# A change to a kernel

A Trainium2 kernel in Tile for eight cores. Each change is traced through the code before it is run; then its result is given, and at the end why.

## The inputs

From the reference program:

~~~python
D_MODEL = 1024
BATCH = 1
SEQ = 512
DEPTH = 2
CHUNK = 64
Q_BLOCK = 128
HEAD_DIM = 64
A_HEADS = 4
A_V_DIM = 2 * HEAD_DIM
B_HEADS = 8
B_KV_HEADS = 2
B_GROUP = B_HEADS // B_KV_HEADS
WINDOW = 128
W_CHUNKS = WINDOW // CHUNK
BAND = (W_CHUNKS + 1) * CHUNK
C_HEADS = 8
IDX_HEADS = 4
IDX_DIM = 32
TOPK_MAX = 256
NUM_BUCKETS = 32
MAX_DISTANCE = 1024
REL_HEADS = A_HEADS + B_HEADS + C_HEADS
N_BRANCH = 3
BRANCH_WIDTH = 512
N_GROUPS = 4
EXPERTS_PER_GROUP = 4
N_EXPERTS = N_GROUPS * EXPERTS_PER_GROUP
TOP_E = 2
EXPERT_FF = 256
EPS = 1e-6
NEG = -1e30
COL_SIZES = (A_HEADS * 2 * HEAD_DIM, A_HEADS * 2 * HEAD_DIM, A_HEADS * A_V_DIM,
             B_HEADS * HEAD_DIM, B_KV_HEADS * HEAD_DIM, B_KV_HEADS * HEAD_DIM,
             C_HEADS * HEAD_DIM, HEAD_DIM, HEAD_DIM,
             IDX_HEADS * IDX_DIM, IDX_DIM, IDX_HEADS)
IN_COLS = sum(COL_SIZES)
kernel_name = 'hybrid_chunk_causal_block'
_drawn_inputs = setup_float32
def setup_float32(seed: int = 0) -> dict:
    key = jax.random.key(0)
    ks = jax.random.split(key, 20)
    def nrm(k, shape, scale):
        return jax.random.normal(k, shape, jnp.float32) * scale
    return {
        'x': nrm(ks[0], (BATCH, SEQ, D_MODEL), 1.0),
        'rel_bias': nrm(ks[1], (NUM_BUCKETS, REL_HEADS), 0.5),
        'norm_mix_g': 1.0 + nrm(ks[2], (DEPTH, D_MODEL), 0.05),
        'w_in': nrm(ks[3], (DEPTH, D_MODEL, IN_COLS), D_MODEL ** -0.5),
        'qk_norm_g': 1.0 + nrm(ks[4], (DEPTH, N_BRANCH, 2, HEAD_DIM), 0.05),
        'diff_lambda': nrm(ks[5], (DEPTH, 4, HEAD_DIM), 0.1),
        'diff_subln_g': 1.0 + nrm(ks[6], (DEPTH, A_V_DIM), 0.05),
        'sinks': nrm(ks[7], (DEPTH, B_HEADS), 0.5),
        'w_branch': nrm(ks[8], (DEPTH, N_BRANCH, BRANCH_WIDTH, D_MODEL), BRANCH_WIDTH ** -0.5),
        'w_gate': nrm(ks[9], (DEPTH, D_MODEL, N_BRANCH * D_MODEL), D_MODEL ** -0.5),
        'b_gate': nrm(ks[10], (DEPTH, N_BRANCH * D_MODEL), 0.02),
        'w_out': nrm(ks[11], (DEPTH, D_MODEL, D_MODEL), D_MODEL ** -0.5),
        'norm_ffn_g': 1.0 + nrm(ks[12], (DEPTH, D_MODEL), 0.05),
        'w_router_group': nrm(ks[13], (DEPTH, D_MODEL, N_GROUPS), D_MODEL ** -0.5),
        'b_router_group': nrm(ks[14], (DEPTH, N_GROUPS), 0.01),
        'w_router_expert': nrm(ks[15], (DEPTH, D_MODEL, N_EXPERTS), D_MODEL ** -0.5),
        'b_router_expert': nrm(ks[16], (DEPTH, N_EXPERTS), 0.01),
        'w_ff_gate': nrm(ks[17], (DEPTH, N_EXPERTS, D_MODEL, EXPERT_FF), D_MODEL ** -0.5),
        'w_ff_up': nrm(ks[18], (DEPTH, N_EXPERTS, D_MODEL, EXPERT_FF), D_MODEL ** -0.5),
        'w_ff_down': nrm(ks[19], (DEPTH, N_EXPERTS, EXPERT_FF, D_MODEL), EXPERT_FF ** -0.5),
    }
def setup_float32(seed=0):
    import zlib
    import numpy as np
    out = dict(_drawn_inputs(seed))
    spreads = {}
    factors = {'sinks': 8.0, 'b_gate': 2.763, 'b_router_group': 3.116, 'b_router_expert': 3.148}
    for name, (base, spread) in spreads.items():
        noise = np.random.default_rng([zlib.crc32(name.encode()), seed]).standard_normal(out[name].shape)
        drawn = base * np.exp(spread * noise) if base else spread * noise
        out[name] = __import__('jax').numpy.asarray(drawn.astype(out[name].dtype))
    for name, factor in factors.items():
        out[name] = (out[name] * factor).astype(out[name].dtype)
    return out
def setup_inputs():
    return {k: jnp.asarray(v).astype(jnp.bfloat16) for k, v in setup_float32(0).items()}
~~~

## The kernel

This version passes the check below. Parts that the changes do not touch are left out, as marked.

~~~python
import math
import ml_dtypes
import numpy as np
import concourse.bass as bass
from concourse import mybir
A = mybir.ActivationFunctionType
O = mybir.AluOpType
X = mybir.AxisListType.X
F32 = mybir.dt.float32
F16 = mybir.dt.float16
BF = mybir.dt.bfloat16
G8 = [list(range(8))]
EPS = 1e-6
NEG = -1e30
AX8 = ("core_a", "core_b", "hbm")
def input_shard_spec():
    return {
        "x": (None, AX8, None),
        "w_branch": (None, None, None, AX8),
        "w_ff_gate": (None, AX8, None, None),
        "w_ff_up": (None, AX8, None, None),
        "w_ff_down": (None, AX8, None, None),
    }
def _bucket(rel):
    n = np.abs(rel)
    nf = np.maximum(n, 1).astype(np.float32)
    large = 8 + (np.log(nf / np.float32(8)).astype(np.float32) / np.float32(math.log(1024 / 8)) * np.float32(8)).astype(np.int32)
    large = np.minimum(large, 15)
    return np.where(rel > 0, 16, 0) + np.where(n < 8, n, large)
# ... lines 30 to 42 left out
    cb = np.concatenate([i128, np.full((128, 128), 1 / 1024), bd, rev, dup, np.full((128, 128), 1 / 128)], 1).astype(bf)
# ... lines 44 to 60 left out
def kernel(tc, ins, outs):
    nc = tc.nc
    from contextlib import ExitStack
    with ExitStack() as es:
        _body(tc, nc, ins, outs, es)
def _body(tc, nc, ins, outs, es):
    from contextlib import contextmanager
    ET = mybir.EngineType
# ... lines 69 to 76 left out
    tab = nc.dram_tensor("k_tab", [20, 1024], BF)
# ... lines 78 to 82 left out
    def ps(shape, dt=F32, tag="ps"):
        per = 2048 // (2 if dt in (F16, BF) else 4)
        t = pp.tile([128, per], dt, name=tag, tag=tag, bufs=4)
        n = 1
        for s in shape[1:]:
            n *= s
        v = t[0:shape[0], 0:n]
        if len(shape) == 3:
            v = v.rearrange("p (a b) -> p a b", a=shape[1])
        return v
    mm = nc.tensor.matmul
    V = nc.vector
    S = nc.scalar
    Pl = nc.gpsimd
    SP = nc.sync
    LNSET = "natural_log_exp_and_others"
    EXSET = "exp_and_others"
    def after(dma, ins_):
        tc.add_manual_dep(
            dma.ins, ins_.ins.name,
            mybir.DependencyInfo(mybir.DependencyClass.Sync, mybir.DependencyReason.DATA), reason="load order",
        )
    TAGS = {
# ... lines 106 to 111 left out
    def T(shape, dt, name, bufs=1):
        tag, bufs = TAGS.get(name, (name, bufs))
        return ap_.tile(shape, dt, name=name, tag=tag, bufs=bufs)
# ... lines 115 to 117 left out
    prm = cp.tile([16, 128], BF, name="prm")
    SP.dma_start(out=prm[:], in_=ins["norm_mix_g"][:, :].rearrange("l (k p) -> (l k) p", p=128))
    cb = cp.tile([128, 896], BF, name="cb")
    SP.dma_start(out=cb[:, 0:256], in_=cbd[:, 0:256])
    ident = cb[:, 0:128]
# ... lines 123 to 126 left out
    o128 = cb[:, 768:896]
    prm2 = cp.tile([32, 128], BF, name="prm2")
    qkr = ins["qk_norm_g"][:, :, :, :].rearrange("l b t d -> (l b t) d")
    W = [{}, {}]
    def load_s2(l):
        W[l]["s2"] = wp.tile([128, 8, 292], BF, name="ws2", tag="ws2")
        wi = ins["w_in"][l].rearrange("(k p) c -> p k c", p=128)
        return SP.dma_start(out=W[l]["s2"][:], in_=wi[:, :, 2816:3108])
    def load_s1(l):
        W[l]["s1"] = wp.tile([128, 8, 256], BF, name="ws1", tag="ws1")
        wi = ins["w_in"][l].rearrange("(k p) c -> p k c", p=128)
        return SP.dma_start(out=W[l]["s1"][:], in_=wi[:, :, 2048:2304])
    def load_kv(l, half, i0=0, i1=4):
        if half == 0 and i0 == 0:
            W[l]["kv"] = wp.tile([128, 8, 1024], BF, name="wkv", tag="w16")
        wi = ins["w_in"][l].rearrange("(k p) c -> p k c", p=128)
        first = None
        for i in range(i0, i1):
            d = SP.dma_start(
                out=W[l]["kv"][:, 2 * i:2 * i + 2, half * 512:half * 512 + 512],
                in_=wi[:, 2 * i:2 * i + 2, 512 + half * 512:1024 + half * 512],
            )
            first = first or d
        return first
    def load_q(l):
        W[l]["q"] = wp.tile([128, 8, 512], BF, name="wq", tag="wq")
        wi = ins["w_in"][l].rearrange("(k p) c -> p k c", p=128)
        for i in range(4):
            SP.dma_start(out=W[l]["q"][:, 2 * i:2 * i + 2, :], in_=wi[:, 2 * i:2 * i + 2, 0:512])
    def load_qt(l):
        W[l]["qt"] = wp.tile([128, 8, 128], BF, name="wqt", tag="wqt")
        return SP.dma_start(
            out=W[l]["qt"][:],
            in_=ins["w_in"][l, :, bass.ds(pid * 128 + (pid // 4) * 256 + 1536, 128)].rearrange("(k p) c -> p k c", p=128),
        )
    def load_g(l, n):
        w = W[l]
        if n == 0:
            w["g"] = wp.tile([128, 8, 3, 128], BF, name="wg", tag="wg")
        return SP.dma_start(
            out=w["g"][:, :, n, :],
            in_=ins["w_gate"][l, :, bass.ds(pid * 128 + n * 1024, 128)].rearrange("(k p) c -> p k c", p=128),
        )
    def load_b(l):
        w = W[l]
        w["b"] = wp.tile([128, 12, 128], BF, name="wb", tag="wb")
        first = None
        for n in range(3):
            d = SP.dma_start(out=w["b"][:, 4 * n:4 * n + 4, :], in_=ins["w_branch"][l, n].rearrange("(t p) c -> p t c", p=128))
            first = first or d
        return first
    def load_gb(l):
        first = load_g(l, 0)
        load_g(l, 1)
        load_g(l, 2)
        load_b(l)
        return first
    def load_o(l, i0=0, i1=8):
        if i0 == 0:
            W[l]["o"] = wp.tile([128, 8, 1024], BF, name="wo", tag="wo")
        first = None
        for i in range(i0, i1):
            d = SP.dma_start(out=W[l]["o"][:, i, :], in_=ins["w_out"][l, i * 128:(i + 1) * 128, :])
            first = first or d
        return first
    def load_ffe(l, e):
        w = W[l]
        if e == 0:
            w["fg"] = wp.tile([128, 2, 8, 256], BF, name="wfg", tag="wfg", bufs=1)
            w["fu"] = wp.tile([128, 2, 8, 256], BF, name="wfu", tag="wfu", bufs=1)
# ... lines 197 to 205 left out
    def load_fd(l):
        w = W[l]
        w["fd"] = wp.tile([128, 4, 1024], BF, name="wfd", tag="wfd", bufs=1)
        first = None
        for e in range(2):
            for f in range(2):
                d = SP.dma_start(out=w["fd"][:, 2 * e + f, :], in_=ins["w_ff_down"][l, e, f * 128:(f + 1) * 128, :])
                first = first or d
        return first
    def load_ff(l):
        load_ffe(l, 0)
        load_ffe(l, 1)
        load_fd(l)
# ... lines 219 to 221 left out
    mkh = cp.tile([128, 256], BF, name="mkh")
    jd = cp.tile([128, 256], F32, name="jd")
    rb = cp.tile([32, 20], BF, name="rb")
    oh = T([32, 1024], BF, "oh")
    ch = cp.tile([128, 192], F16, name="ch")
    mka = cp.tile([128, 704], BF, name="mka")
# ... lines 228 to 230 left out
    snk = cp.tile([128, 2, 4], BF, name="snk")
    bgt = cp.tile([128, 2, 3], BF, name="bgt")
    wr = cp.tile([128, 2, 8, 20], BF, name="wr")
    rbias = cp.tile([64, 2, 20], BF, name="rbias")
    selt = cp.tile([16, 256], F16, name="selt")
# ... lines 236 to 249 left out
    def mid_constants():
        Pl.dma_start(out=mka[:], in_=mkd[bass.ds(pid, 1), 0:704].to_broadcast([128, 704]))
        Pl.dma_start(out=ch[:], in_=chd[:, :])
        Pl.dma_start(out=lpt[:], in_=ins["diff_lambda"][:, :, :].rearrange("l f d -> (l f d)").unsqueeze(0).to_broadcast([128, 512]))
        for a in range(2):
            Pl.dma_start(
                out=snk[a * 64:(a + 1) * 64],
                in_=ins["sinks"][:, a::2].unsqueeze(0).to_broadcast([64, 2, 4]),
            )
        for l in range(2):
            for n in range(3):
                Pl.dma_start(
                    out=bgt[:, l, n:n + 1],
                    in_=ins["b_gate"][l:l + 1, bass.ds(pid * 128 + n * 1024, 128)].rearrange("o p -> p o"),
                )
    def late_constants():
        SP.dma_start(out=selt[:], in_=seld[:, bass.ds(pid * 256, 256)])
        for l in range(2):
            SP.dma_start(out=wr[:, l, :, 0:4], in_=ins["w_router_group"][l].rearrange("(k p) c -> p k c", p=128))
            SP.dma_start(out=wr[:, l, :, 4:20], in_=ins["w_router_expert"][l].rearrange("(k p) c -> p k c", p=128))
            SP.dma_start(out=rbias[:, l, 0:4], in_=ins["b_router_group"][l:l + 1, :].to_broadcast([64, 4]))
            SP.dma_start(out=rbias[:, l, 4:20], in_=ins["b_router_expert"][l:l + 1, :].to_broadcast([64, 16]))
    epst = cp.tile([128, 1], F32, name="epst")
    V.memset(epst[:], EPS)
    qbd = cp.tile([128, 12, 128], F16, name="qbd")
    V.memset(qbd[:], 0.0)
    kall = cp.tile([128, 10, 7, 64], F16, name="kall")
    vball = cp.tile([64, 10, 256], F16, name="vball")
    V.memset(kall[:, 0:2], 0.0)
    V.memset(vball[:, 0:2], 0.0)
    gl16 = cp.tile([64, 16], F32, name="gl16")
    el16 = cp.tile([64, 16], F32, name="el16")
    rep1 = cp.tile([64, 8], F32, name="rep1")
    rep2 = cp.tile([64, 8], F32, name="rep2")
    for t in (gl16, el16, rep1, rep2):
        V.memset(t[:], NEG)
    xT = cp.tile([128, 8, 64], F32, name="xT")
    pt = ps([128, 8, 64], BF)
    for k in range(8):
        nc.tensor.transpose(pt[:, k, :], xin[:, k * 128:(k + 1) * 128], ident[0:64, 0:64])
    V.tensor_copy(xT[:], pt)
    pc = cp.tile([128, 48], F32, name="pc")
    pt2 = ps([128, 16], BF)
    nc.tensor.transpose(pt2, prm[:], ident[0:16, 0:16])
    V.tensor_copy(pc[:, 0:16], pt2)
    def gq(l, b, t):
        i = 34 + (l * 3 + b) * 2 + t
        return pc[:, i:i + 1]
    lam_init = [0.8 - 0.6 * math.exp(-0.3 * l) for l in range(2)]
    def gains_setup():
        pt3 = ps([128, 32], BF)
        nc.tensor.transpose(pt3, prm2[:], ident[0:32, 0:32])
        V.tensor_copy(pc[:, 16:48], pt3)
        V.tensor_scalar(pc[:, 46:48], pc[:, 46:48], 0.125, None, O.mult)
        pcq = pc[:, 34:46].rearrange("p (a t) -> p a t", t=2)
        V.tensor_scalar(pcq[:, :, 0], pcq[:, :, 0], 0.125, None, O.mult)
        for l in range(2):
            V.tensor_scalar(pc[:, 32 + l:33 + l], pc[:, 32 + l:33 + l], 1.0 - lam_init[l], None, O.mult)
    sA = cp.tile([128, 2], F32, name="sA")
    nsnk = cp.tile([128, 2, 4], F32, name="nsnk")
    hb = cp.tile([128, 2, 3], F32, name="hb")
    wrf = cp.tile([128, 2, 8, 20], F32, name="wrf")
    bA = cp.tile([128, 4, 512], BF, name="bA")
    bC = cp.tile([128, 4, 512], BF, name="bC")
    bB = cp.tile([128, 4, 192], BF, name="bB")
    def bias_table():
        tsb = T([20, 1024], BF, "tsb")
        for j in range(2):
            p = ps([20, 512])
            mm(p, rb[:], oh[:, j * 512:(j + 1) * 512], start=True, stop=True)
            S.activation(tsb[:, j * 512:(j + 1) * 512], p, A.Copy)
        return SP.dma_start(out=tab[:, :], in_=tsb[:])
    def win(h0, t0, hstep, n):
        base = tab[h0:h0 + 1, bass.ds(t0, 256)]
        return bass.AP(base.tensor, base.offset, [[1, 64], [hstep * 1024, 4], [1, n]])
    def load_bias(which):
        first = None
        for a in range(2):
            sl = slice(a * 64, (a + 1) * 64)
            if which == 0:
                d = SP.dma_start(out=bA[sl], in_=win(0, 448 - pid * 64, 1, 512))
            elif which == 1:
                d = SP.dma_start(out=bB[sl], in_=win(4 + a, 320, 2, 192))
            else:
                d = SP.dma_start(out=bC[sl], in_=win(12 + a, 448 - pid * 64, 2, 512))
            first = first or d
        return first
    lps = cp.tile([128, 2, 2], F32, name="lps")
    lpe = cp.tile([128, 2, 2], F32, name="lpe")
    def lam_sums():
        lpv = lpt[:].rearrange("p (l f t d) -> p l f t d", l=2, f=2, t=2)
        lpp = T([128, 4, 64], F32, "rl")
        V.tensor_tensor(lpp[:].rearrange("p (l f) d -> p l f d", l=2), lpv[:, :, :, 0, :], lpv[:, :, :, 1, :], O.mult)
        V.tensor_reduce(lps[:].rearrange("p l f -> p (l f)"), lpp[:], X, O.add)
    def lam_diff():
        V.memset(sA[:], 1.0)
        for l in range(2):
            V.tensor_tensor(sA[64:128, l:l + 1], lpe[64:128, l, 1:2], lpe[64:128, l, 0:1], O.subtract)
        for l in range(2):
            V.tensor_scalar(sA[64:128, l:l + 1], sA[64:128, l:l + 1], -lam_init[l], None, O.add)
        V.tensor_scalar(nsnk[:], snk[:], -1.0, None, O.mult)
    def rstd_of(out, p, scale=1.0):
        n = p.shape[0]
        S.activation(out, p, A.Ln, bias=epst[0:n], scale=scale)
        S.activation(out, out, A.Exp, scale=-0.5)
    class Norm:
        def __init__(self, gi, hname):
            self.gi = gi
            self.sq = T([128, 8, 64], BF, "sq")
            self.xg = T([128, 8, 64], F32, "xg")
            self.p = ps([128, 64])
            self.hname = hname
        def piece(self, a, b):
            S.activation(self.sq[:, a:b], xT[:, a:b], A.Square)
            for k in range(a, b):
                mm(self.p, o1024, self.sq[:, k, :], start=(k == 0), stop=(k == 7))
            V.tensor_tensor(
                self.xg[:, a:b], xT[:, a:b],
                pc[:, self.gi + a:self.gi + b].unsqueeze(2).to_broadcast([128, b - a, 64]), O.mult,
            )
        def finish(self):
            r = T([128, 64], F32, "nr")
            rstd_of(r[:], self.p)
            self.h = T([128, 8, 64], F16, self.hname)
            for a in (0, 4):
                self.last = V.tensor_tensor(
                    self.h[:, a:a + 4], self.xg[:, a:a + 4], r[:].unsqueeze(1).to_broadcast([128, 4, 64]), O.mult
                )
            return self.h
    @contextmanager
    def coll(sems, souts, stream=None):
        with tc.collective(replica_groups=G8, shared_outs=souts, sems=sems, stream=stream) as cc:
            yield cc
# ... lines 383 to 385 left out
    for l in range(2):
# ... lines 387 to 392 left out
        with coll(6, [kix[:], kall[:, 2:10], vball[:, 2:10], vall[:], hall[:], qrv[:]]) as cc:
# ... lines 394 to 400 left out
            kis = T([128, 64], F16, "kis")
            kis_i = S.activation(kis[:], kpi, A.Copy)
            i0 = cc.remote_dma_broadcast_einops(kix[:], kis[:], remote_sem=cc.sems[0], repeat="R p f -> S p R f")
            cc.wait_inc(cc.sems[0], i0, acquire=[kix[:]])
            def hall_send():
                i4 = cc.remote_dma_broadcast_einops(
                    hall[:].rearrange("p r t c -> p r (t c)"), h[:].rearrange("p t c -> p (t c)"),
                    remote_sem=cc.sems[4], repeat="R p f -> S p R f",
                )
                cc.wait_inc(cc.sems[4], i4, acquire=[hall[:]])
            hall_send()
            if l == 0:
                after(load_s1(0), kis_i)
                load_qt(0)
                mid_constants()
            qi = ps([128, 64])
            for k in range(8):
                mm(qi, w["s2"][:, k, 128:256], h[:, k, :], start=(k == 0), stop=(k == 7))
            qis = T([128, 64], F16, "qis")
            S.activation(qis[:], qi, A.Copy)
            wi_ = ps([128, 4])
            for a in range(2):
                for k in range(8):
                    mm(wi_[a * 64:(a + 1) * 64], h[:, k, :], w["s2"][:, k, 288:292], start=(k == 0), stop=(k == 7))
            wis = T([128, 4], F32, "wis")
            wis_i = V.tensor_copy(wis[:], wi_)
            if l == 0:
                gains_setup()
                bias_table()
                load_q(0)
                load_bias(0)
            def q_proj(b):
                p = ps([128, 4, 64])
                for t in range(4):
                    for k in range(8):
                        mm(p[:, t, :], w["q"][:, k, t * 128:(t + 1) * 128], h[:, k, :], start=(k == 0), stop=(k == 7))
                qsq = T([128, 4, 64], BF, "qsq", 2)
                S.activation(qsq[:], p, A.Square)
                return p, qsq
            def q_rstd(qsq):
                sp = ps([128, 4, 64])
                mm(sp, bd64, qsq[:], start=True, stop=True)
                qr = T([128, 4, 64], F32, "qr", 2)
                rstd_of(qr[:], sp)
                return qr
            def q_scale(b, p, qr, a):
                sl = slice(a * 64, (a + 1) * 64)
                V.scalar_tensor_tensor(
                    qbd[sl, b * 4:(b + 1) * 4, sl], p[sl], gq(l, b, 0)[sl], qr[sl], O.mult, O.mult
                )
            qtp = {}
            def qt_mm(k0, k1):
                if k0 == 0:
                    qtp[0] = ps([128, 512])
                for k in range(k0, k1):
                    mm(qtp[0], w["qt"][:, k, :], hall[:, :, k, :], start=(k == 0), stop=(k == 7))
            def qt_send():
                p = qtp[0]
                qsq = T([128, 512], BF, "qsqt")
                S.activation(qsq[:], p, A.Square)
                sp = ps([128, 512])
                mm(sp, bd64, qsq[:], start=True, stop=True)
                qr = T([128, 512], F32, "qrt")
                rstd_of(qr[:], sp)
                qs = T([128, 512], F16, "qst")
                gc = pc[:, 46 + l:47 + l]
                if l == 0:
                    V.scalar_tensor_tensor(qs[:], p, gc, qr[:], O.mult, O.mult)
                else:
                    S.activation(qs[:], p, A.Copy, scale=gc)
                    Pl.tensor_tensor(qs[:], qs[:], qr[:], O.mult)
                i5 = cc.remote_dma_broadcast_einops(
                    qrv[:], qs[:].rearrange("p (s c) -> p s c", s=8), remote_sem=cc.sems[5], rearrange="R p S c -> S p R c",
                )
                cc.wait_inc(cc.sems[5], i5, acquire=[qrv[:]])
            def qt_fill():
                for a in range(2):
                    sl = slice(a * 64, (a + 1) * 64)
                    Pl.tensor_copy(qbd[sl, 4:12, sl], qrv[sl])
            kp = ps([128, 7, 64])
            def k_projA():
                for t in range(4):
                    for k in range(8):
                        mm(kp[:, t, :], w["kv"][:, k, t * 128:(t + 1) * 128], h[:, k, :], start=(k == 0), stop=(k == 7))
            def k_projB():
                for t, src, c0 in ((6, w["s2"], 0), (4, w["s1"], 0), (5, w["s1"], 64)):
                    for a in range(2):
                        for k in range(8):
                            mm(
                                kp[a * 64:(a + 1) * 64, t, :], src[:, k, c0:c0 + 64], h[:, k, :],
                                start=(k == 0), stop=(k == 7), tile_position=(0, a * 64),
                            )
                ksq = T([128, 7, 64], BF, "ksq")
                S.activation(ksq[:], kp, A.Square)
                return ksq
            def k_rstd(ksq):
                ksp = ps([128, 7, 64])
                mm(ksp, bd64, ksq[:], start=True, stop=True)
                kr = T([128, 7, 64], F32, "kr")
                rstd_of(kr[:], ksp)
                return kr
            def k_send(kr):
                ks = T([128, 7, 64], F16, "ks")
                V.scalar_tensor_tensor(ks[:, 0:4], kp[:, 0:4], gq(l, 0, 1), kr[:, 0:4], O.mult, O.mult)
                V.scalar_tensor_tensor(ks[:, 4:6], kp[:, 4:6], gq(l, 1, 1), kr[:, 4:6], O.mult, O.mult)
                ki = V.scalar_tensor_tensor(ks[:, 6], kp[:, 6], gq(l, 2, 1), kr[:, 6], O.mult, O.mult)
                i1 = cc.remote_dma_broadcast_einops(
                    kall[:, 2:10].rearrange("p r t c -> p r (t c)"), ks[:].rearrange("p t c -> p (t c)"),
                    remote_sem=cc.sems[1], repeat="R p f -> S p R f",
                )
                cc.wait_inc(cc.sems[1], i1, acquire=[kall[:, 2:10]])
                return ki
            vs = T([64, 640], F16, "vs")
            vbs = T([64, 256], F16, "vbs")
            def v_proj1():
                vp = ps([64, 512])
                for k in range(8):
                    mm(vp, h[:, k, :], w["kv"][:, k, 512:1024], start=(k == 0), stop=(k == 7))
                return vp
            def v_proj2():
                vp2 = ps([64, 192])
                for k in range(8):
                    mm(vp2[:, 128:192], h[:, k, :], w["s2"][:, k, 64:128], start=(k == 0), stop=(k == 7))
                for k in range(8):
                    mm(vp2[:, 0:128], h[:, k, :], w["s1"][:, k, 128:256], start=(k == 0), stop=(k == 7))
                return vp2
            def v_send(vp, vp2):
                S.activation(vs[:, 0:512], vp, A.Copy)
                S.activation(
                    vs[:, 512:640].rearrange("p (t d) -> p t d", t=2),
                    vp2[:, 128:192].unsqueeze(1).to_broadcast([64, 2, 64]), A.Copy,
                )
                i3 = cc.remote_dma_broadcast_einops(
                    vall[:], vs[:], remote_sem=cc.sems[3], repeat="R (b j) f -> S (R j) b f", sizes={"b": 4, "j": 16}
                )
                cc.wait_inc(cc.sems[3], i3, acquire=[vall[:]])
                vbs_i = S.activation(
                    vbs[:].rearrange("p (g t d) -> p g t d", g=2, t=2),
                    vp2[:, 0:128].rearrange("p (g d) -> p g d", g=2).unsqueeze(2).to_broadcast([64, 2, 2, 64]), A.Copy,
                )
                i2 = cc.remote_dma_broadcast_einops(
                    vball[:, 2:10], vbs[:], remote_sem=cc.sems[2], repeat="R p f -> S p R f"
                )
                cc.wait_inc(cc.sems[2], i2, acquire=[vball[:, 2:10]])
                return vbs_i
            acc = T([128, 256], F32, "acc")
            def idx_mm():
                pl = [ps([128, 256], tag="sc") for _ in range(4)]
                for hh in range(4):
                    sl = slice(hh * 32, (hh + 1) * 32)
                    for a in range(2):
                        mm(pl[hh][a * 64:(a + 1) * 64], qis[sl, :], kix[sl, 4 * a:4 * a + 4, :], start=True, stop=True)
                return pl
            rls = {}
            def idx_relu(pl, hh):
                rls[hh] = T([128, 256], F32, "rl", 2)
                S.activation(rls[hh][:], pl[hh], A.Relu)
            def idx_acc(hh):
                V.scalar_tensor_tensor(
                    acc[:], rls[hh][:], wis[:, hh:hh + 1], (mkh[:] if hh == 0 else acc[:]), O.mult, O.add
                )
            def idx_order():
                u = T([128, 256], F32, "rl", 2)
                S.activation(u[:], acc[:], A.Abs)
                V.tensor_tensor(u[:], u[:], jd[:], O.mult)
                V.tensor_tensor(acc[:], acc[:], u[:], O.subtract)
            Lst = T([128, 128], F32, "Lst")
            wk = T([128, 256], F32, "wk")
            nk = [0]
            def tk(n):
                for _ in range(n):
                    i = nk[0]
                    if i > 30:
                        return
                    nk[0] += 1
                    r = i // 2
                    src = acc if r == 0 else wk
                    if i % 2 == 0:
                        V.max(Lst[:, 8 * r:8 * r + 8], src[:])
                    else:
                        V.match_replace(wk[:], Lst[:, 8 * r:8 * r + 8], src[:], -3e38)
            if l == 0:
                pl = idx_mm()
                for hh in range(4):
                    idx_relu(pl, hh)
                    idx_acc(hh)
                k_projA()
                idx_order()
                ksq = k_projB()
                kr = k_rstd(ksq)
                qt_mm(0, 8)
                tk(2)
                lam_sums()
                tk(1)
                ki = k_send(kr)
                S.activation(lpe[:], lps[:], A.Exp)
                after(load_kv(0, 1), ki)
                load_bias(1)
                load_g(0, 0)
                load_bias(2)
                load_g(0, 1)
                q0 = q_proj(0)
                tk(4)
                qt_send()
                qr0 = q_rstd(q0[1])
                tk(2)
                q_scale(0, q0[0], qr0, 0)
                tk(1)
                q_scale(0, q0[0], qr0, 1)
                lam_diff()
                tk(4)
                qt_fill()
            else:
                k_projA()
                pl = idx_mm()
                idx_relu(pl, 0)
                idx_relu(pl, 1)
                ksq = k_projB()
# ... lines 619 to 630 left out
                vp = v_proj1()
                tk(1)
                q_scale(0, q0[0], qr0, 0)
                tk(1)
                q_scale(0, q0[0], qr0, 1)
                qt_send()
                tk(6)
        os_ = T([128, 12, 64], F16, "os")
        oall = T([128, 8, 12, 64], F16, "oall")
        tg = T([128, 3, 512], F16, "tg")
        stA = {}
        def A_score(t):
            p = ps([128, 512], tag="sc")
            mm(p, revm, bA[:, t], start=True, stop=False)
            if l == 0:
                mm(p, o128, mka[:, 0:512], start=False, stop=False)
            mm(p, qbd[:, t], kall[:, 2:10, t, :], start=False, stop=True)
            return p
        def softmax_e(p):
            nm = T([128, 1], F32, "nm", 4)
            red = V.tensor_reduce(nm[:], p, X, O.max, negate=True)
            e = T([128, 512], F16, "e", 3)
            sm = T([128, 1], F32, "sm", 4)
            S.activation(
                e[:].rearrange("p (b r j) -> p r b j", r=8, b=4), p.rearrange("p (r b j) -> p r b j", r=8, b=4),
                A.Exp, bias=nm[:], accum_out=sm[:],
            )
            return e, sm, red
        def A_recip(st):
            rr = T([128, 1], F32, "rr", 4)
            V.reciprocal(rr[:], st[1][:])
            dd = T([128, 64], F16, "dd", 4)
            Pl.tensor_scalar(dd[:], dsel, rr[:], sA[:, l:l + 1], O.mult, O.mult)
            return dd
        def A_tr(st, dd):
            e = st[0]
            pT = ps([128, 4, 64])
            for b in range(4):
                mm(pT[:, b, :], e[:, b * 128:(b + 1) * 128], dd[:], start=True, stop=True)
            pTs = T([128, 4, 64], F16, "pTs", 4)
            S.activation(pTs[:], pT, A.Copy)
            return pTs
        def A_pv(t, pTs):
            for b in range(4):
                mm(oA[:, t, :], vall[:, b, t * 128:(t + 1) * 128], pTs[:, b, :], start=(b == 0), stop=(b == 3))
# ... lines 676 to 682 left out
        def B_score(j):
            p = ps([128, 2, 192])
            mm(p, revm, bB[:, 2 * j:2 * j + 2], start=True, stop=False)
            if l == 0:
                mm(p, o128, mka[:, 512:704].unsqueeze(1).to_broadcast([128, 2, 192]), start=False, stop=False)
            for i in range(2):
                mm(p[:, i, :], qbd[:, 4 + 2 * j + i], kB[:, :, j, :], start=False, stop=(i == 1))
            return p
        def B_exp(pB):
            V.tensor_tensor(nmB[:], nmB[:], nsnk[:, l], O.min)
            sB = T([128, 4], F32, "sB")
            V.tensor_tensor(sB[:], nmB[:], nsnk[:, l], O.subtract)
            for i in range(4):
                S.activation(eB[:, i], pB[i // 2][:, i % 2, :], A.Exp, bias=nmB[:, i:i + 1], accum_out=smB[:, i:i + 1])
            S.activation(esB[:], sB[:], A.Exp)
        def B_diag():
            V.tensor_tensor(smB[:], smB[:], esB[:], O.add)
            V.reciprocal(smB[:], smB[:])
            for i in range(4):
                V.tensor_scalar(dB[:, i], identh, smB[:, i:i + 1], None, O.mult)
        def B_tr(j):
            pT = ps([64, 4, 128])
            for i in range(4):
                mm(pT[:, i, :], eB[:, i, j * 64:(j + 1) * 64], dB[:, i], start=True, stop=True)
            pTs = T([64, 4, 128], F16, "pTB", 3)
            S.activation(pTs[:], pT, A.Copy)
            return pTs
        def B_pv(pTl):
            oB = ps([128, 4, 128])
            for g in range(2):
                for j in range(3):
                    mm(
                        oB[:, 2 * g:2 * g + 2], vB[:, j, g * 128:(g + 1) * 128], pTl[j][:, 2 * g:2 * g + 2],
                        start=(j == 0), stop=(j == 2),
                    )
            for a in range(2):
                sl = slice(a * 64, (a + 1) * 64)
                bo = S.activation(os_[sl, 4:8, :], oB[sl, :, sl], A.Copy)
            return bo
        gps = {}
        def gate_mm(n, k0=0, k1=8):
            if k0 == 0:
                gps[n] = ps([128, 512])
            for k in range(k0, k1):
                mm(gps[n], w["g"][:, k, n, :], hall[:, :, k, :], start=(k == 0), stop=(k == 7))
            return gps[n]
        def warm(n, cols=512):
            junk = ps([128, 512])
            for _ in range(n):
                mm(junk[:, 0:cols], ident, bA[:, 0, 0:cols], start=True, stop=True)
        def gate_act(n, p):
            S.activation(tg[:, n], p, A.Tanh, bias=hb[:, l, n:n + 1], scale=0.5)
        def gate_raw(n):
            S.activation(tg[:, n], gps[n], A.Copy)
        def gate_fin(n):
            S.activation(tg[:, n], tg[:, n], A.Tanh, bias=hb[:, l, n:n + 1], scale=0.5)
        sel = T([128, 256], BF, "sel")
        def select():
            Lsw = T([128, 128], F32, "Lsw")
            V.tensor_copy(Lsw[0:64], Lst[64:128])
            V.tensor_copy(Lsw[64:128], Lst[0:64])
            V.tensor_tensor(Lst[:], Lst[:], Lsw[:, ::-1], O.max)
            thr = T([128, 1], F32, "thr")
            V.tensor_reduce(thr[:], Lst[:], X, O.min)
            V.tensor_scalar(sel[:], acc[:], thr[:], None, O.is_lt)
        def out_A():
            osq = T([128, 4, 64], BF, "osq")
            S.activation(osq[:], oA, A.Square)
            sp = ps([128, 4, 64])
            mm(sp, o128, osq[:], start=True, stop=True)
            orr = T([128, 4, 64], F32, "orr")
            rstd_of(orr[:], sp)
            return orr
        def C_score(t):
            p = ps([128, 512], tag="sc")
            mm(p, revm, bC[:, t], start=True, stop=False)
            if l == 0:
                mm(p, o128, mka[:, 0:512], start=False, stop=False)
            mm(p, qbd[:, 8 + t], kall[:, 2:10, 6, :], start=False, stop=False)
            return p
        pa = [A_score(t) for t in range(4)]
        if l == 1:
            vp2 = v_proj2()
            vi = v_send(vp, vp2)
            after(load_b(1), vi)
            load_o(1)
            load_ff(1)
        Pl.tensor_copy(kB[:], kall[:, bass.ds(pid, 3), 4:6, :])
        st0 = softmax_e(pa[0])
        tk(1)
        st1 = softmax_e(pa[1])
        tk(1)
        dd0 = A_recip(st0)
        pts0 = A_tr(st0, dd0)
        if l == 0:
            vp = v_proj1()
        st2 = softmax_e(pa[2])
        dd1 = A_recip(st1)
        tk(1)
        pts1 = A_tr(st1, dd1)
        st3 = softmax_e(pa[3])
        dd2 = A_recip(st2)
        tk(1)
        pts2 = A_tr(st2, dd2)
        tk(1)
        dd3 = A_recip(st3)
        if l == 0:
            vp2 = v_proj2()
            vi = v_send(vp, vp2)
            after(load_g(0, 2), vi)
            load_b(0)
            late_constants()
        pts3 = A_tr(st3, dd3)
        if l == 1:
            qt_fill()
        Pl.tensor_copy(vB[:], vball[:, bass.ds(pid, 3), :])
        if l == 0:
            pb0 = B_score(0)
            pb1 = B_score(1)
            pC = [C_score(t) for t in range(4)]
        oA = ps([128, 4, 64])
        A_pv(0, pts0)
        A_pv(1, pts1)
        A_pv(2, pts2)
        A_pv(3, pts3)
        orr = out_A()
        if l == 1:
            pb0 = B_score(0)
            pb1 = B_score(1)
        tk(2)
        V.tensor_reduce(nmB[:, 0:2], pb0, X, O.max, negate=True)
        tk(1)
        V.tensor_reduce(nmB[:, 2:4], pb1, X, O.max, negate=True)
        tk(1)
        B_exp((pb0, pb1))
        S.preload_act_table_set(EXSET)
        if l == 1:
            pC = [C_score(t) for t in range(4)]
        gate_mm(0)
        tk(2)
        V.scalar_tensor_tensor(os_[:, 0:4], oA, pc[:, 32 + l:33 + l], orr[:], O.mult, O.mult)
        tk(1)
        B_diag()
        tk(1)
        pTl = [B_tr(0), B_tr(1), B_tr(2)]
        gate_raw(0)
        gate_mm(1)
        bo = B_pv(pTl)
        gate_raw(1)
        if l == 0:
            after(load_o(0, 0, 4), bo)
        tk(31)
        select()
        if l == 0:
            V.tensor_scalar(hb[:], bgt[:], 0.5, None, O.mult)
        with coll(2, [oall[:]]) as cc:
# ... lines 839 to 843 left out
            def C_sel(t):
                for a in range(2):
                    mm(pC[t][:, a * 256:(a + 1) * 256], dupm[a], sel[:], start=False, stop=(a == 1))
            def C_recip(st):
                rr = T([128, 1], F32, "rr", 4)
                V.reciprocal(rr[:], st[1][:])
                return rr
            def C_dd(rr):
                dd = T([128, 128], F16, "ddC", 4)
                V.tensor_scalar(dd[:], identh, rr[:], None, O.mult)
                return dd
            def C_tr(st, dd):
                e = st[0]
                pT = ps([128, 4, 128], tag="sc")
                for b in range(4):
                    mm(pT[:, b, :], e[:, b * 128:(b + 1) * 128], dd[:], start=True, stop=True)
                return pT
            def C_copy(pT, how):
                pTs = T([128, 4, 128], F16, "pTC", 4)
                if how == 0:
                    S.activation(pTs[:], pT, A.Copy)
                elif how == 1:
                    V.tensor_copy(pTs[:], pT)
                else:
                    S.activation(pTs[:, 0:2], pT[:, 0:2], A.Copy)
                    V.tensor_copy(pTs[:, 2:4], pT[:, 2:4])
                return pTs
            def C_pv(t, pTs):
                for b in range(4):
                    mm(oC[:, t, :], vall[:, b, 512:640], pTs[:, b, :], start=(b == 0), stop=(b == 3))
            for t in range(4):
                C_sel(t)
            st0 = softmax_e(pC[0])
            st1 = softmax_e(pC[1])
            st2 = softmax_e(pC[2])
            gate_mm(2, 0, 3)
            d0 = C_dd(C_recip(st0))
            st3 = softmax_e(pC[3])
            d1 = C_dd(C_recip(st1))
            pt0 = C_tr(st0, d0)
            pt1 = C_tr(st1, d1)
            pts0 = C_copy(pt0, 1)
            pts1 = C_copy(pt1, 0)
            d2 = C_dd(C_recip(st2))
            pt2 = C_tr(st2, d2)
            d3 = C_dd(C_recip(st3))
            pts2 = C_copy(pt2, 0)
            pt3 = C_tr(st3, d3)
            pts3 = C_copy(pt3, 2)
            oC = ps([128, 4, 128])
            C_pv(0, pts0)
            C_pv(1, pts1)
            C_pv(2, pts2)
            C_pv(3, pts3)
            gate_mm(2, 3, 8)
            S.activation(os_[0:64, 8:12, :], oC[0:64, :, 0:64], A.Copy)
            osc_i = V.tensor_copy(os_[64:128, 8:12, :], oC[64:128, :, 64:128])
            i2 = cc.remote_dma_broadcast_einops(
                oall[:, :, 8:12, :].rearrange("p r t c -> p r (t c)"), os_[:, 8:12].rearrange("p t c -> p (t c)"),
                remote_sem=cc.sems[1], repeat="R p f -> S p R f",
            )
            cc.wait_inc(cc.sems[1], i2, acquire=[oall[:, :, 8:12, :]])
            if l == 0:
                after(load_o(0, 4, 8), osc_i)
                for which, (b_, m_) in enumerate(((bA, mka[:, 0:512]), (bB, mka[:, 512:704]), (bC, mka[:, 0:512]))):
                    Pl.tensor_tensor(b_[:], b_[:], m_.unsqueeze(1).to_broadcast([128, 4, m_.shape[1]]), O.add)
            gate_fin(0)
            gate_fin(1)
            gate_act(2, gps[2])
        S.preload_act_table_set(LNSET)
        sacc = None
        for n in range(3):
# ... lines 916 to 919 left out
            if n == 2:
                warm(2)
            for c_, r_ in zip(hs, rs):
                for t in range(4):
                    mm(p[:, c_], w["b"][:, n * 4 + t, :], oall[:, r_, n * 4 + t, :], start=(t == 0), stop=(t == 3))
            for c_ in hs:
                V.scalar_tensor_tensor(sn[:, c_], tg[:, n, c_], 1.0, p[:, c_], O.add, O.mult)
            if n:
                for c_ in hs:
                    sn_i = V.tensor_tensor(sn[:, c_], sn[:, c_], sacc[:, c_], O.add)
            sacc = sn
        if l == 0:
            after(load_ffe(0, 0), sn_i)
        warm(9)
        sT = T([128, 8, 64], F16, "sT")
        with coll(1, [sT[:]]) as cc:
# ... lines 936 to 941 left out
        for hf in range(2):
# ... lines 943 to 947 left out
            if hf:
                warm(3)
            elif l == 0:
                after(load_ffe(0, 1), zi)
            xs_ = xT[:, 4 * hf:4 * hf + 4]
            V.scalar_tensor_tensor(xs_, zp, 0.5, xs_, O.mult, O.add)
            nm2.piece(4 * hf, 4 * hf + 4)
        warm(4)
        h2 = nm2.finish()
        sq, xg = nm2.sq, nm2.xg
# ... lines 958 to 960 left out
        with coll(4, [h2all[:], gall[:]]) as cc:
            for j, (a, b) in enumerate(((0, 2), (2, 5), (5, 8))):
                i1 = cc.remote_dma_broadcast_einops(
                    h2all[:, :, a:b].rearrange("p r t c -> p r (t c)"),
# ... lines 965 to 978 left out
            lo = T([64, 20], F32, "lo")
            V.scalar_tensor_tensor(lo[:], lg, rc[:], rbias[:, l], O.mult, O.add)
            V.tensor_copy(gl16[:, 0:4], lo[:, 0:4])
            m8 = T([64, 8], F32, "m8r")
# ... lines 983 to 1025 left out
                def part_mm(p, wt, k0, k1):
                    r = None
                    for k in range(k0, k1):
                        r = mm(p, w[wt][:, e, k, f * 128:(f + 1) * 128], h2all[:, :, k, :], start=(k == 0), stop=(k == 7))
                    return r
# ... lines 1031 to 1051 left out
            def gate_b(e):
                pg = ps([128, 512])
                mm(pg, selt[:, e * 128:(e + 1) * 128], gall[:].rearrange("p r c -> p (r c)"), start=True, stop=True)
                gb = T([128, 512], F16, "gb", 2)
                S.activation(gb[:], pg, A.Copy)
                gbs.append(gb)
            def gmul(i):
                V.tensor_tensor(hid[i][:], hid[i][:], gbs[i // 2][:], O.mult)
# ... lines 1060 to 1091 left out
        def piece_of(t, j):
            a, b = pieces[j]
            return t[:, a * 512:b * 512].rearrange("p (s f) -> p s f", s=8)
        if l == 1:
            xall = wp.tile([64, 8, 1024], BF, name="xall", tag="w16")
        else:
            nm1 = Norm(8, "hT")
        with coll(3, [recv[:]]) as cc:
# ... lines 1100 to 1127 left out
            def summed(j):
                a, b = pieces[j]
                rv = piece_of(recv, j)
                p = ps([128, b - a, 64])
                for r in range(8):
                    mm(p, identh, rv[:, r].rearrange("p (t c) -> p t c", c=64), start=(r == 0), stop=(r == 7))
                return p
            if l == 0:
                def add(j, p):
                    a, b = pieces[j]
                    V.tensor_tensor(xT[:, a:b], p, xT[:, a:b], O.add)
                    nm1.piece(a, b)
# ... lines 1140 to 1172 left out
~~~

## The check

Each version is built for the chip and then run in the instruction-level simulator with its race detector on. The run must end, and the outputs must be finite and agree with the reference within bounds. A version can fail by a data race, a semaphore race, a deadlock, NaN or inf, wrong values, a read of memory that it has not written, or a refusal by the build. The simulator fills memory that was never written with NaN and refuses most reads of bytes that still belong to an earlier tile. Tile gives a tile its slot at its first write; tiles of one tag take their slots in the order in which the code first writes them, while other ready work may be reordered; a deadlock over slots is found when the kernel is built.

## Change 1, to the kernel above

~~~diff
--- before.py
+++ after.py
@@ -352,6 +352,10 @@
         n = p.shape[0]
         S.activation(out, p, A.Ln, bias=epst[0:n], scale=scale)
         S.activation(out, out, A.Exp, scale=-0.5)
+    def warm(n, cols=512):
+        junk = ps([128, 512])
+        for _ in range(n):
+            mm(junk[:, 0:cols], ident, bC[:, 0, 0:cols], start=True, stop=True)
     class Norm:
         def __init__(self, gi, hname):
             self.gi = gi
@@ -410,8 +414,6 @@
                 cc.wait_inc(cc.sems[4], i4, acquire=[hall[:]])
             hall_send()
             if l == 0:
-                after(load_s1(0), kis_i)
-                load_qt(0)
                 mid_constants()
             qi = ps([128, 64])
             for k in range(8):
@@ -425,6 +427,8 @@
             wis = T([128, 4], F32, "wis")
             wis_i = V.tensor_copy(wis[:], wi_)
             if l == 0:
+                after(load_s1(0), wis_i)
+                load_qt(0)
                 gains_setup()
                 bias_table()
                 load_q(0)
@@ -464,8 +468,9 @@
                 rstd_of(qr[:], sp)
                 qs = T([128, 512], F16, "qst")
                 gc = pc[:, 46 + l:47 + l]
+                r = None
                 if l == 0:
-                    V.scalar_tensor_tensor(qs[:], p, gc, qr[:], O.mult, O.mult)
+                    r = V.scalar_tensor_tensor(qs[:], p, gc, qr[:], O.mult, O.mult)
                 else:
                     S.activation(qs[:], p, A.Copy, scale=gc)
                     Pl.tensor_tensor(qs[:], qs[:], qr[:], O.mult)
@@ -473,6 +478,7 @@
                     qrv[:], qs[:].rearrange("p (s c) -> p s c", s=8), remote_sem=cc.sems[5], rearrange="R p S c -> S p R c",
                 )
                 cc.wait_inc(cc.sems[5], i5, acquire=[qrv[:]])
+                return r
             def qt_fill():
                 for a in range(2):
                     sl = slice(a * 64, (a + 1) * 64)
@@ -580,11 +586,11 @@
                     else:
                         V.match_replace(wk[:], Lst[:, 8 * r:8 * r + 8], src[:], -3e38)
             if l == 0:
+                k_projA()
                 pl = idx_mm()
                 for hh in range(4):
                     idx_relu(pl, hh)
                     idx_acc(hh)
-                k_projA()
                 idx_order()
                 ksq = k_projB()
                 kr = k_rstd(ksq)
@@ -596,20 +602,20 @@
                 S.activation(lpe[:], lps[:], A.Exp)
                 after(load_kv(0, 1), ki)
                 load_bias(1)
-                load_g(0, 0)
-                load_bias(2)
-                load_g(0, 1)
                 q0 = q_proj(0)
                 tk(4)
-                qt_send()
                 qr0 = q_rstd(q0[1])
-                tk(2)
+                V.tensor_tensor(bA[:], bA[:], mka[:, 0:512].unsqueeze(1).to_broadcast([128, 4, 512]), O.add)
                 q_scale(0, q0[0], qr0, 0)
                 tk(1)
                 q_scale(0, q0[0], qr0, 1)
+                warm(3)
+                qi_ = qt_send()
+                after(load_g(0, 0), qi_)
+                load_bias(2)
+                load_g(0, 1)
                 lam_diff()
-                tk(4)
-                qt_fill()
+                tk(3)
             else:
                 k_projA()
                 pl = idx_mm()
@@ -642,8 +648,6 @@
         def A_score(t):
             p = ps([128, 512], tag="sc")
             mm(p, revm, bA[:, t], start=True, stop=False)
-            if l == 0:
-                mm(p, o128, mka[:, 0:512], start=False, stop=False)
             mm(p, qbd[:, t], kall[:, 2:10, t, :], start=False, stop=True)
             return p
         def softmax_e(p):
@@ -726,10 +730,6 @@
             for k in range(k0, k1):
                 mm(gps[n], w["g"][:, k, n, :], hall[:, :, k, :], start=(k == 0), stop=(k == 7))
             return gps[n]
-        def warm(n, cols=512):
-            junk = ps([128, 512])
-            for _ in range(n):
-                mm(junk[:, 0:cols], ident, bA[:, 0, 0:cols], start=True, stop=True)
         def gate_act(n, p):
             S.activation(tg[:, n], p, A.Tanh, bias=hb[:, l, n:n + 1], scale=0.5)
         def gate_raw(n):
@@ -768,43 +768,38 @@
             load_o(1)
             load_ff(1)
         Pl.tensor_copy(kB[:], kall[:, bass.ds(pid, 3), 4:6, :])
-        st0 = softmax_e(pa[0])
+        st = [None] * 4
+        dd = [None] * 4
+        st[0] = softmax_e(pa[0])
         tk(1)
-        st1 = softmax_e(pa[1])
+        st[1] = softmax_e(pa[1])
         tk(1)
-        dd0 = A_recip(st0)
-        pts0 = A_tr(st0, dd0)
+        dd[0] = A_recip(st[0])
+        st[2] = softmax_e(pa[2])
+        tk(1)
+        dd[1] = A_recip(st[1])
+        st[3] = softmax_e(pa[3])
+        tk(1)
+        dd[2] = A_recip(st[2])
+        tk(1)
+        dd[3] = A_recip(st[3])
         if l == 0:
             vp = v_proj1()
-        st2 = softmax_e(pa[2])
-        dd1 = A_recip(st1)
-        tk(1)
-        pts1 = A_tr(st1, dd1)
-        st3 = softmax_e(pa[3])
-        dd2 = A_recip(st2)
-        tk(1)
-        pts2 = A_tr(st2, dd2)
-        tk(1)
-        dd3 = A_recip(st3)
-        if l == 0:
             vp2 = v_proj2()
             vi = v_send(vp, vp2)
             after(load_g(0, 2), vi)
             load_b(0)
             late_constants()
-        pts3 = A_tr(st3, dd3)
-        if l == 1:
-            qt_fill()
+        pts = [A_tr(st[t], dd[t]) for t in range(4)]
+        qt_fill()
         Pl.tensor_copy(vB[:], vball[:, bass.ds(pid, 3), :])
         if l == 0:
             pb0 = B_score(0)
             pb1 = B_score(1)
             pC = [C_score(t) for t in range(4)]
         oA = ps([128, 4, 64])
-        A_pv(0, pts0)
-        A_pv(1, pts1)
-        A_pv(2, pts2)
-        A_pv(3, pts3)
+        for t in range(4):
+            A_pv(t, pts[t])
         orr = out_A()
         if l == 1:
             pb0 = B_score(0)
@@ -881,12 +876,14 @@
             st3 = softmax_e(pC[3])
             d1 = C_dd(C_recip(st1))
             pt0 = C_tr(st0, d0)
+            gate_mm(2, 3, 4)
             pt1 = C_tr(st1, d1)
+            gate_mm(2, 4, 5)
+            d2 = C_dd(C_recip(st2))
+            d3 = C_dd(C_recip(st3))
             pts0 = C_copy(pt0, 1)
             pts1 = C_copy(pt1, 0)
-            d2 = C_dd(C_recip(st2))
             pt2 = C_tr(st2, d2)
-            d3 = C_dd(C_recip(st3))
             pts2 = C_copy(pt2, 0)
             pt3 = C_tr(st3, d3)
             pts3 = C_copy(pt3, 2)
@@ -895,7 +892,7 @@
             C_pv(1, pts1)
             C_pv(2, pts2)
             C_pv(3, pts3)
-            gate_mm(2, 3, 8)
+            gate_mm(2, 5, 8)
             S.activation(os_[0:64, 8:12, :], oC[0:64, :, 0:64], A.Copy)
             osc_i = V.tensor_copy(os_[64:128, 8:12, :], oC[64:128, :, 64:128])
             i2 = cc.remote_dma_broadcast_einops(
@@ -905,7 +902,7 @@
             cc.wait_inc(cc.sems[1], i2, acquire=[oall[:, :, 8:12, :]])
             if l == 0:
                 after(load_o(0, 4, 8), osc_i)
-                for which, (b_, m_) in enumerate(((bA, mka[:, 0:512]), (bB, mka[:, 512:704]), (bC, mka[:, 0:512]))):
+                for which, (b_, m_) in enumerate(((bB, mka[:, 512:704]), (bC, mka[:, 0:512]))):
                     Pl.tensor_tensor(b_[:], b_[:], m_.unsqueeze(1).to_broadcast([128, 4, m_.shape[1]]), O.add)
             gate_fin(0)
             gate_fin(1)
~~~

### Trace

1. The hunks, in order.
- `warm` moves out of the layer loop; its moving operand becomes `bC[:, 0, 0:cols]` instead of `bA[:, 0, 0:cols]`; `junk` takes a PSUM slot of tag "ps".
- `after(load_s1(0), kis_i)` and `load_qt(0)` move down, behind `wis_i`; tiles "ws1" and "wqt".
- `qt_send` returns `r`, the Vector write of `qs`, or None.
- Layer 0: `k_projA()` moves ahead of `idx_mm()`; tile `kp`, tag "ps".
- Layer 0: the `load_g` and `load_bias(2)` calls move behind `qt_send`; the mask add on `bA` appears; `warm(3)` appears; `qt_fill` leaves this place.
- `A_score` loses its `mka` matmul.
- A phase: four softmaxes and reciprocals, then four `A_tr`; tiles "e", "sm", "dd", "pTs", and tag "ps". `qt_fill()` runs there for both layers.
- C phase: `gate_mm(2, ...)` is split 3..4, 4..5, 5..8; `C_dd` calls move.
- The trailing Pool mask loop drops `bA`.

2. Does `warm` have its names? `ps`, `mm`, `ident` and `bC` are all assigned earlier in `_body`: `bC = cp.tile([128, 4, 512], BF, name="bC")` stands above `rstd_of`. The shape [128,512] bf16 against `ident` [128,128] gives 128x512 fp32, 2048 bytes, one bank. That is legal.

3. Who writes the bytes of `bC` before `warm` reads them? The writer printed is in `load_bias`: `d = SP.dma_start(out=bC[sl], in_=win(12 + a, 448 - pid * 64, 2, 512))`, reached only with `which` neither 0 nor 1. The calls in layer 0, in code order after the change, are `load_bias(0)` after `bias_table()` (bA), `load_bias(1)` after `load_kv(0, 1)` (bB), then `q_proj(0)`, `tk(4)`, `q_rstd`, the bA add, the two `q_scale` calls, `warm(3)`, `qi_ = qt_send()`, `after(load_g(0, 0), qi_)`, and only then `load_bias(2)`. So `warm(3)` is traced before the first printed write of `bC`.

4. Can tracking put the load ahead of the warm matmuls? Dependencies follow program order: the matmul reads a tile with no earlier writer, so no read-after-write edge exists; the later DMA into `bC` gets a write-after-read edge on the matmul. That keeps the load behind the reads, the opposite of what is needed. The DMA is also tied behind `qi_` in spirit by its place after `load_g(0, 0)`.

5. Is there another initialiser? The memsets shown cover `epst`, `qbd`, `kall`, `vball`, `gl16`, `el16`, `rep1`, `rep2` and `sA`. The only other write to `bC` is the Pool add near the end of layer 0. Lines 383 to 385, 387 to 392 and 394 to 400 are left out; the diff does not touch them. In the old code the first read of `bC` was `C_score`, after `load_bias(2)`, so nothing printed called for an earlier write. In the old code, every printed `warm` call followed the load of the `bA` it then read; the new operand loses that. The three matmuls therefore read [128,512] bf16 that nobody has written, on the first trip. `junk` is read by no one, so the values would not spread, but the read itself is of unwritten memory.

6. Does the fourth `e` deadlock? "e" has bufs 3 at the call (TAGS is left out). `softmax_e(pa[3])` writes the fourth `e`, while `e` of `st[0]` is freed only by `A_tr(st[0], dd[0])`, later in code. `A_tr(0)` needs `dd[0]`, e0 and a "ps" slot; the "ps" tiles first written before its `pT` are `vp` and `vp2`, which depend on `h` and weights, not on e3. `A_tr(0)` runs, frees e0, and e3 proceeds. The C phase has the same shape: st0, st1, st2, then `softmax_e(pC[3])`, then `C_tr(st0, d0)`. "sm", "rr", "dd" and "pTs" each have 4. No cycle.

7. Do the "ps" slots suffice around `warm(3)`? First writes go `kp`, `ksp`, `qtp[0]`, the q0 tile, the `q_rstd` sum, `junk`, the `qt_send` sum. The fifth follows the last use of `ksp` (the Ln in `rstd_of`) or of `kp` (`k_send`); `junk` takes the other's slot or that of the q0 tile after `q_scale`; none waits on `qt_send`. `qtp[0]` holds one until `qt_send`. It drains.

8. Is `bA` masked once and in time? `load_bias(0)` and the `mka` load in `mid_constants()` are traced before the Vector add. Both operands are bf16 in SBUF, shape [128,4,512]. The removed matmul added `o128`-weighted `mka`, the mean of 128 equal rows, which is `mka` itself. The add persists, and the end loop no longer adds to `bA`, so layer 1 sees it once as before.

9. Are the moved weight loads ahead of their reads? `load_s1(0)` precedes `k_projB`, `load_qt(0)` precedes `qt_mm(0, 8)`, and `load_g(0, 0)` and `(0, 1)` precede `gate_mm(0)`. `qt_fill()` now precedes `B_score` and `C_score` in layer 0, which read `qbd[:, 4:12]`; it follows `qt_send` and its acquire of `qrv`. All in order.

10. Does splitting `gate_mm(2)` break its accumulation? The trips are 0..2, 3, 4, 5..7, with `start` only at k=0 and `stop` at k=7. The bank holds only `gps[2]`. The Trainium skill has `first_mm` clear only the bank it writes, so `pt0`, `pt1` and `oC` in other banks leave the sum alone.

11. Weighing. One fault stands: `warm(3)` in layer 0 reads `bC` before any write, on every schedule. The forecast is a refused read of unwritten memory; a NaN report on the way or a build complaint about a tile without a writer are the lesser alternatives.

Verdict before the run: it reads memory that it has not written, or goes out of bounds (chance of passing: 5 in 100).

### Result

The version read memory that it had not written, or went out of bounds.

~~~text
concourse.bass_interp.WorkerFailure: Worker process crashed during simulation: 1 (exit code 1), 2 (exit code 1), 3 (exit code 1), 4 (exit code 1), 5 (exit code 1), 6 (exit code 1), 7 (exit code 1), 8 (exit code 1)
Worker 1 raised RuntimeError: Attempt to read data for sbuf tensor bC_191 (id: 39) accessed memory that's uninitialized
(The other workers' errors are in this exception's `raised`, and on stderr.)
~~~

## Trying a fix

Steps 3 to 5 found this fault. The uninitialized sbuf tensor `bC_191` (id: 39) of Worker 1 is the `bC` read by `warm(3)`. A repair must give `warm` written bytes; `bA`, loaded and masked by then, does so without moving `load_bias(2)` ahead of `qt_send`.

~~~diff
--- before.py
+++ after.py
@@ -356,5 +356,5 @@
         junk = ps([128, 512])
         for _ in range(n):
-            mm(junk[:, 0:cols], ident, bC[:, 0, 0:cols], start=True, stop=True)
+            mm(junk[:, 0:cols], ident, bA[:, 0, 0:cols], start=True, stop=True)
     class Norm:
         def __init__(self, gi, hname):
~~~

Both halves of `bA` are loaded by `load_bias(0)` and the Vector add is traced before `warm(3)`, so its matmuls wait for written bytes. The later `warm` calls read `bA` as before, and the Pool loop no longer writes it. The operand keeps its shape and dtype, and `junk` its bank. What remains is a second fault in the rest of the change, chiefly the `e` slots with four softmaxes, which look free of a cycle. Chance of passing: 87 in 100.

The patched version passed the check.

The passing run confirms that reading `bA` removes the read of unwritten memory and that no second fault stood behind it in the simulator; the patched version was not run on a chip. The patch cures the fault. It gives up the change's new operand and its independence from `bA`: `warm(3)` now waits for the load and the Vector mask add. Every printed `warm` call shares the mended line, so no other place needs it.

## Why change 1 failed

The deciding rule is the check's own: a matmul's read of memory that was never written is refused, even when nobody uses the result. Before the change every printed `warm` call came after the load of `bA`, which it then read, so the rule was kept without any further order.

On a chip (not run) only stray bytes would reach `junk`, which nobody reads. The Trainium skill says a `first_mm` matmul overwrites, and the printed users of those slots begin with `start`. So only the checker objects.

The trace in hindsight. Steps 3 and 4 decided it, and they hold. Step 5 rested partly on left-out lines for the absence of another initialiser of `bC`; the message settles that none had run. Step 6 assumed 3 slots for "e" and 4 for its neighbours while `TAGS` is left out; a deadlock over slots is found when the kernel is built, and the failing version got through the build into the simulator, so none was found in either phase; the patched version carries the same softmax order and passed. The slots, the `bA` mask add, the split `gate_mm(2)` and the moved loads passed with it, though no run tested any of them alone. The trace named no second fault, and none showed.

To carry over. When a filler or warm-up matmul is moved earlier or given a new operand, find the writes that cover the bytes it reads and check that they precede the first call in code order, even if the result is discarded.
